# A change to a kernel

A Trainium2 kernel in Tile. Each change is traced through the code before it is run; then its result is given, and at the end why.

## The inputs

From the reference program:

~~~python
D_MODEL = 2048
BATCH = 1
SEQ = 256
DEPTH = 2
N_MIXERS = 2
N_ATTN_LAYERS = (DEPTH + N_MIXERS - 1) // N_MIXERS
N_RNN_LAYERS = DEPTH // N_MIXERS
GRID_W = 64
ROPE_THETA = 10000.0
HEAD_DIM = 128
N_Q_HEADS = D_MODEL // HEAD_DIM
N_KV_HEADS = 4
GQA_GROUP = N_Q_HEADS // N_KV_HEADS
Q_BLOCK = 128
ROPE_AXIS_DIM = HEAD_DIM // 2
ROPE_FREQS = ROPE_AXIS_DIM // 2
QKV_DIM = (N_Q_HEADS + 2 * N_KV_HEADS) * HEAD_DIM
D_RNN = D_MODEL
RNN_BLOCK_W = 256
RNN_BLOCKS = D_RNN // RNN_BLOCK_W
CONV_W = 4
CONV_LEFT = 2
CONV_RIGHT = CONV_W - 1 - CONV_LEFT
LRU_C = 8.0
D_FF = -(-8 * D_MODEL // (3 * 256)) * 256
EPS = 1e-6
kernel_name = "hybrid_axial_gqa_rglru_encoder"
_drawn_inputs = setup_inputs
def setup_inputs(seed: int = 0) -> dict:
    key = jax.random.key(seed)
    ks = jax.random.split(key, 24)
    f32 = jnp.float32
    def nrm(k, shape, fan_in):
        return jax.random.normal(k, shape, f32) * (fan_in ** -0.5)
    def small(k, shape, scale=0.01):
        return jax.random.normal(k, shape, f32) * scale
    u = jax.random.uniform(ks[15], (N_RNN_LAYERS, 2, D_RNN), f32, minval=0.9, maxval=0.999)
    s_lam = u ** (1.0 / LRU_C)
    rnn_lambda = jnp.log(s_lam) - jnp.log1p(-s_lam)
    return {
        "x": jax.random.normal(ks[0], (BATCH, SEQ, D_MODEL), f32),
        "norm_mix": 1.0 + small(ks[1], (DEPTH, D_MODEL), 0.02),
        "norm_ffn": 1.0 + small(ks[2], (DEPTH, D_MODEL), 0.02),
        "attn_w_qkv": nrm(ks[3], (N_ATTN_LAYERS, D_MODEL, QKV_DIM), D_MODEL),
        "attn_q_gain": 1.0 + small(ks[4], (N_ATTN_LAYERS, HEAD_DIM), 0.02),
        "attn_k_gain": 1.0 + small(ks[5], (N_ATTN_LAYERS, HEAD_DIM), 0.02),
        "attn_w_o": nrm(ks[6], (N_ATTN_LAYERS, N_Q_HEADS * HEAD_DIM, D_MODEL), N_Q_HEADS * HEAD_DIM),
        "rnn_w_in": nrm(ks[7], (N_RNN_LAYERS, D_MODEL, 2 * D_RNN), D_MODEL),
        "rnn_conv_w": nrm(ks[8], (N_RNN_LAYERS, CONV_W, D_RNN), CONV_W),
        "rnn_conv_b": small(ks[9], (N_RNN_LAYERS, D_RNN)),
        "rnn_w_a": nrm(ks[10], (N_RNN_LAYERS, 2, RNN_BLOCKS, RNN_BLOCK_W, RNN_BLOCK_W), RNN_BLOCK_W),
        "rnn_b_a": small(ks[11], (N_RNN_LAYERS, 2, D_RNN)),
        "rnn_w_i": nrm(ks[12], (N_RNN_LAYERS, 2, RNN_BLOCKS, RNN_BLOCK_W, RNN_BLOCK_W), RNN_BLOCK_W),
        "rnn_b_i": small(ks[13], (N_RNN_LAYERS, 2, D_RNN)),
        "rnn_lambda": rnn_lambda,
        "rnn_w_out": nrm(ks[14], (N_RNN_LAYERS, D_RNN, D_MODEL), D_RNN),
        "ffn_w_gate": nrm(ks[16], (DEPTH, D_MODEL, D_FF), D_MODEL),
        "ffn_w_up": nrm(ks[17], (DEPTH, D_MODEL, D_FF), D_MODEL),
        "ffn_w_down": nrm(ks[18], (DEPTH, D_FF, D_MODEL), D_FF),
    }
def setup_inputs(seed=0):
    import zlib
    import numpy as np
    out = dict(_drawn_inputs(seed))
    spreads = {}
    factors = {'norm_mix': 3.765,
     'norm_ffn': 2.669,
     'attn_q_gain': 8.0,
     'attn_k_gain': 8.0,
     'rnn_b_a': 44.938,
     'rnn_b_i': 32.626,
     'rnn_conv_b': 3.228}
    for name, (base, spread) in spreads.items():
        noise = np.random.default_rng([zlib.crc32(name.encode()), seed]).standard_normal(out[name].shape)
        drawn = base * np.exp(spread * noise) if base else spread * noise
        out[name] = __import__('jax').numpy.asarray(drawn.astype(out[name].dtype))
    for name, factor in factors.items():
        out[name] = (out[name] * factor).astype(out[name].dtype)
    return out
~~~

## The kernel

This version passes the check below.

~~~python
from contextlib import ExitStack
from functools import partial
import numpy as np
import concourse.bacc as bacc
import concourse.bass as bass
import concourse.tile as tile
from concourse import mybir
from concourse._compat import with_exitstack
from concourse.bass_utils import run_bass_kernel_spmd
F32 = mybir.dt.float32
F32R = mybir.dt.float32r
AF = mybir.ActivationFunctionType
ALU = mybir.AluOpType
AX = mybir.AxisListType
P = 128
S = 256
D = 2048
KT = D // P
NQ = 16
NKV = 4
GROUP = NQ // NKV
NBLK = 8
DFF = 5632
PARTS = [16, 14, 14]
HALF = 8
COMMON = {"ss", "sq", "nv", "nr", "rsq_t", "fg", "fu"}
EPS = 1e-6
LRU_C = 8.0
GRID_W = 64
GELU_C = 0.7978845608028654
PK = {}
_o = 0
for _n, _w in (
    ("norm_mix", 32), ("norm_ffn", 32), ("conv_w", 64), ("conv_b", 16),
    ("b_a", 32), ("b_i", 32), ("lam", 32), ("gains", 4),
):
    PK[_n] = _o
    _o += _w
PKW = _o
@with_exitstack
def trunk(ctx, tc, w, out):
    nc = tc.nc
    act, dve, pool, pe, sync = nc.scalar, nc.vector, nc.gpsimd, nc.tensor, nc.sync
    cst = ctx.enter_context(tc.tile_pool(name="cst", bufs=1))
    wp = ctx.enter_context(tc.tile_pool(name="wp", bufs=3))
    xp = ctx.enter_context(tc.tile_pool(name="xp", bufs=16))
    tp = ctx.enter_context(tc.tile_pool(name="tp", bufs=2))
    scope = [tp]
    ps_a = ctx.enter_context(tc.tile_pool(name="ps_a", bufs=4, space=bass.MemoryType.PSUM))
    ps_m = ctx.enter_context(tc.tile_pool(name="ps_m", bufs=4, space=bass.MemoryType.PSUM))
    uid = [0]
    def nm(s):
        uid[0] += 1
        return f"{s}_{uid[0]}"
    def tmp(tag, shape=(P, S), dt=F32, bufs=2):
        pl = tp if tag in COMMON else scope[-1]
        return pl.tile(list(shape), dt, tag=tag, name=nm(tag), bufs=bufs)
    def load_w(src, kt, pieces=1):
        parts = []
        for a in range(0, kt, HALF):
            n = min(HALF, kt - a)
            raw = wp.tile([P, HALF, P], F32, tag="raw", name=nm("raw"), bufs=6)
            hi = wp.tile([P, HALF, P], F32R, tag="hi", name=nm("hi"), bufs=5)
            lo = wp.tile([P, HALF, P], F32R, tag="lo", name=nm("lo"), bufs=5)
            for i in range(0, n, n // pieces):
                sl = slice(i, i + n // pieces)
                sync.dma_start(out=raw[:, sl, :], in_=src[:, a + i : a + sl.stop, :])
                act.copy(hi[:, sl, :], raw[:, sl, :])
                dve.tensor_tensor(lo[:, sl, :], raw[:, sl, :], hi[:, sl, :].bitcast(F32), ALU.subtract)
            parts += [(hi[:, i, :], lo[:, i, :]) for i in range(n)]
        return parts
    order = [(w["w_qkv"][h % 24], KT) for h in range(NQ, NQ + 24)]
    order += [(w["w_o"][j], KT) for j in range(KT)]
    def ffn_order(l):
        at = np.cumsum([0] + PARTS)
        units = [[(w[f"w_{m}{l}"][i], KT) for m in ("gate", "up")] for i in range(at[-1])]
        seq = units[: at[1]]
        for p, n in enumerate(PARTS):
            more = units[at[p + 1] : at[p + 2]] if p + 1 < len(PARTS) else []
            seq += more[:1] + [[(w[f"w_down{l}_{p}"][j], n) for j in range(KT)]] + more[1:]
        return sum(seq, [])
    order += ffn_order(0)
    for b in range(NBLK):
        order += [(w["w_in"][k + 2 * b + i], KT) for k in (0, KT) for i in range(2)]
    order += [(w["w_out"][j], KT) for j in range(KT)]
    order += ffn_order(1)
    loaded = []
    taken = [0]
    def chunk(ahead=1):
        n = taken[0]
        taken[0] += 1
        while len(loaded) < min(n + 1 + ahead, len(order)):
            loaded.append(load_w(*order[len(loaded)], pieces=1 if loaded else 2))
        got, loaded[n] = loaded[n], None
        return got
    clock = [0]
    waiting = []
    def later(delay, fn):
        waiting.append((clock[0] + delay, fn))
    def step():
        clock[0] += 1
        due = [i for i, (t, _) in enumerate(waiting) if t <= clock[0]]
        if due:
            waiting.pop(due[0])[1]()
    def flush():
        while waiting:
            waiting.pop(0)[1]()
    def new_acc():
        return ps_a.tile([P, 2 * S], F32, tag="acc", name=nm("acc"))
    def blocks(acc, wt, xs, k0, k1):
        for k in range(k0, k1):
            hi, lo = wt[k]
            pe.matmul(acc, hi, xs[k], start=(k == 0), stop=False)
            pe.matmul(acc[:, S:], lo, xs[k][:, :S], start=False, stop=(k == len(wt) - 1))
            step()
    def project(wt, xs):
        acc = new_acc()
        blocks(acc, wt, xs, 0, len(wt))
        return acc
    def project_sum(wt, xs):
        acc = new_acc()[:, :S]
        for k, (hi, lo) in enumerate(wt):
            pe.matmul(acc, hi, xs[k][:, :S], start=(k == 0), stop=False)
            pe.matmul(acc, hi, xs[k][:, S:], start=False, stop=False)
            pe.matmul(acc, lo, xs[k][:, :S], start=False, stop=(k == len(wt) - 1))
            step()
        return acc
    def evac(acc, tag):
        t = tmp(tag)
        act.copy(t, acc[:, S:])
        dve.tensor_tensor(t, acc[:, :S], t, ALU.add)
        return t
    def split(dst, src):
        dve.tensor_copy(dst[:, :S], src)
        dve.tensor_tensor(dst[:, S:], src, dst[:, :S].bitcast(F32), ALU.subtract)
    xq = [cst.tile([P, 4, S], F32, tag=f"x{k}", name=f"x{k}") for k in range(KT // 4)]
    x_sb = [xq[k // 4][:, k % 4, :] for k in range(KT)]
    pk = cst.tile([P, PKW], F32, tag="pk", name="pk")
    at = ctx.enter_context(ExitStack())
    ap = at.enter_context(tc.tile_pool(name="ap", bufs=2))
    scope.append(ap)
    cn = ap.tile([P, 2 * S + 2 * P], F32, tag="cn", name="cn", bufs=1)
    ones = cst.tile([P, P], F32, tag="ones", name="ones")
    eps_t = cst.tile([P, 1], F32, tag="eps", name="eps_t")
    act.dma_start(out=pk, in_=w["pk"])
    pool.memset(ones, 1.0)
    pool.memset(eps_t, EPS)
    rope_c, rope_s = cn[:, :S], cn[:, S : 2 * S]
    ident, perm = cn[:, 2 * S : 2 * S + P], cn[:, 2 * S + P :]
    def col(name, i):
        o = PK[name] + i
        return pk[:, o : o + 1]
    class Norm:
        def __init__(self, gname, gofs):
            self.g = (gname, gofs)
            self.xs = []
            self.ss = tmp("ss", bufs=1)
        def add(self, k):
            self.scale(k)
            self.square(k, pool)
        def scale(self, k):
            g = col(self.g[0], self.g[1] + k)
            t = xp.tile([P, 2 * S], F32R, tag="xg", name=nm("xg"), bufs=16)
            act.activation(t[:, :S], x_sb[k], AF.Copy, scale=g)
            dve.scalar_tensor_tensor(t[:, S:], x_sb[k], g, t[:, :S].bitcast(F32), ALU.mult, ALU.subtract)
            self.xs.append(t)
        def square(self, k, eng):
            sq = self.ss if k == 0 else tmp("sq", bufs=4)
            if eng is act:
                act.activation(sq, x_sb[k], AF.Square)
            else:
                eng.tensor_tensor(sq, x_sb[k], x_sb[k], ALU.mult)
            if k:
                pool.tensor_tensor(self.ss, self.ss, sq, ALU.add)
        def finish_later(self):
            later(5, self.finish)
        def finish(self):
            pst = ps_m.tile([P, 2 * S], F32, tag="pm", name=nm("pm"))
            pe.matmul(pst[:, :S], ones, self.ss, start=True, stop=True)
            self.v = tmp("nv", bufs=1)
            dve.tensor_scalar(self.v, pst[:, :S], 1.0 / D, EPS, ALU.mult, ALU.add)
            self.r = rsqrt(self.v, "nr")
    def rsqrt(v, tag):
        r = tmp(tag)
        t = tmp("rsq_t")
        table_act(t, v, AF.Ln)
        table_act(r, t, AF.Exp, scale=-0.5)
        dve.tensor_tensor(t, v, r, ALU.mult)
        dve.scalar_tensor_tensor(t, t, -0.5, r, ALU.mult, ALU.mult)
        dve.scalar_tensor_tensor(r, t, 1.5, r, ALU.add, ALU.mult)
        return r
    def add_residual(j, acc, norm):
        dve.tensor_tensor(x_sb[j], x_sb[j], acc[:, :S], ALU.add)
        dve.tensor_tensor(x_sb[j], x_sb[j], acc[:, S:], ALU.add)
        if norm is not None:
            norm.add(j)
    prev = [None]
    def table_op(i):
        if prev[0] is not None:
            tc.add_manual_dep(
                i.ins, prev[0].ins.name,
                mybir.DependencyInfo(mybir.DependencyClass.NoSync, mybir.DependencyReason.DATA),
                reason="activation tables",
            )
        prev[0] = i
    def table_act(*a, **k):
        table_op(act.activation(*a, **k))
    def ln_exp_tables():
        table_op(act.preload_act_table_set("natural_log_exp_and_others"))
    ln_exp_tables()
    n0 = Norm("norm_mix", 0)
    for i in range(4):
        sync.dma_start(out=xq[i], in_=w["x"][:, 4 * i : 4 * i + 4, :])
        if i == 0:
            first = chunk(0)
    for k in range(KT):
        n0.scale(k)
    for k in range(KT):
        n0.square(k, act if k % 2 else pool)
    act.dma_start(out=cn, in_=w["cn"])
    eb = ap.tile([P, S], F32, tag="eb", name="eb", bufs=1)
    def first_rms():
        n0.finish()
        dve.tensor_scalar(eb, n0.v, EPS, None, ALU.mult)
    acc0 = project(first, n0.xs)
    later(10, first_rms)
    rope = []
    for i, sc in ((0, float(P) ** -0.5), (2, 1.0)):
        c = ap.tile([P, S], F32, tag=f"rc{i}", name=f"rc{i}", bufs=1)
        s = ap.tile([P, S], F32, tag=f"rs{i}", name=f"rs{i}", bufs=1)
        dve.tensor_scalar(c, rope_c, col("gains", i), sc, ALU.mult, ALU.mult)
        dve.tensor_scalar(s, rope_s, col("gains", i + 1), sc, ALU.mult, ALU.mult)
        rope.append((c, s))
    def head_norm_rope(acc, tabs, dst, then=None, delay=6):
        c, s = tabs
        y = evac(acc, "hy")
        sq = tmp("hsq")
        act.activation(sq, y, AF.Square)
        a = tmp("ha")
        pool.tensor_tensor(a, y, c, ALU.mult)
        def stage():
            pst = ps_m.tile([P, 2 * S], F32, tag="pm", name=nm("pm"))
            pe.matmul(pst[:, :S], ones, sq, start=True, stop=True)
            pe.matmul(pst[:, S:], perm, y, start=True, stop=True)
            v = tmp("hv")
            dve.scalar_tensor_tensor(v, pst[:, :S], 1.0 / P, eb, ALU.mult, ALU.add)
            f = rsqrt(v, "hf")
            b = tmp("hb")
            dve.tensor_tensor(b, pst[:, S:], s, ALU.mult)
            pool.tensor_tensor(a, a, b, ALU.add)
            dve.tensor_tensor(dst, a, f, ALU.mult)
            if then:
                later(14, then)
        later(delay, stage)
    kT = [ap.tile([P, S], F32, tag=f"kT{h}", name=f"kT{h}", bufs=1) for h in range(NKV)]
    vt = [ap.tile([P, 2, P], F32, tag=f"vt{h}", name=f"vt{h}", bufs=1) for h in range(NKV)]
    for h in range(NKV):
        acc = project(chunk(), n0.xs) if h else acc0
        head_norm_rope(acc, rope[1], kT[h], delay=10 if h else 14)
    def value(h, acc):
        t = evac(acc, "hy")
        dve.tensor_tensor(t, t, n0.r, ALU.mult)
        def stage():
            pst = ps_m.tile([P, 2 * S], F32, tag="pm", name=nm("pm"))
            for a in range(2):
                pe.transpose(pst[:, a * P : (a + 1) * P], t[:, a * P : (a + 1) * P], ident)
            act.copy(vt[h][:].rearrange("p a d -> p (a d)"), pst[:, :S])
        later(9, stage)
    for h in range(NKV):
        value(h, project(chunk(), n0.xs))
    def attend(h, acc, dst):
        q = tmp("hq")
        g = h // GROUP
        def scores():
            sc = ps_m.tile([P, 2, S], F32, tag="pm", name=nm("pm"))
            for a in range(2):
                pe.matmul(sc[:, a, :], q[:, a * P : (a + 1) * P], kT[g], start=True, stop=True)
            mx = tmp("mx", (P, 2))
            dve.tensor_reduce(mx, sc, AX.X, ALU.max, negate=True)
            pr = tmp("pr", (P, 2, S))
            sm = tmp("sm", (P, 2))
            for a in range(2):
                table_act(pr[:, a, :], sc[:, a, :], AF.Exp, bias=mx[:, a : a + 1], accum_out=sm[:, a : a + 1])
            rs = tmp("rs", (P, 2))
            dve.reciprocal(rs, sm)
            for a in range(2):
                dve.tensor_scalar(pr[:, a, :], pr[:, a, :], rs[:, a : a + 1], None, ALU.mult)
            def turn():
                pt = ps_m.tile([P, 2, S], F32, tag="pm", name=nm("pm"))
                for b in range(2):
                    for a in range(2):
                        pe.transpose(pt[:, b, a * P : (a + 1) * P], pr[:, a, b * P : (b + 1) * P], ident)
                pT = tmp("pT", (P, 2, S))
                act.copy(pT, pt)
                def values():
                    po = ps_m.tile([P, 2 * S], F32, tag="pm", name=nm("pm"))
                    for b in range(2):
                        pe.matmul(po[:, :S], vt[g][:, b, :], pT[:, b, :], start=(b == 0), stop=(b == 1))
                    split(dst, po[:, :S])
                later(6, values)
            later(11, turn)
        head_norm_rope(acc, rope[0], q, scores)
    def act_tile():
        return xp.tile([P, 2 * S], F32R, tag="act", name=nm("act"), bufs=18)
    o_t = [act_tile() for _ in range(NQ)]
    for h in range(NQ):
        attend(h, project(chunk(h < NQ - 1), n0.xs), o_t[h])
    nf = Norm("norm_ffn", 0)
    head = [(new_acc(), chunk(1 - j)) for j in range(2)]
    for acc, wt in head:
        blocks(acc, wt, o_t, 0, 12)
    flush()
    at.close()
    scope.pop()
    for j in range(KT):
        if j < 2:
            acc, wt = head[j]
            blocks(acc, wt, o_t, 12, KT)
        else:
            acc = project(chunk(), o_t)
        add_residual(j, acc, nf)
    nf.finish_later()
    def ffn(l, norm, nxt):
        def unit(i):
            g = evac(project(chunk(), norm.xs), "fg")
            u = evac(project(chunk(), norm.xs), "fu")
            dve.tensor_tensor(g, g, norm.r, ALU.mult)
            pool.tensor_tensor(u, u, norm.r, ALU.mult)
            table_act(g, g, AF.Silu)
            dve.tensor_tensor(g, g, u, ALU.mult)
            h = act_tile()
            split(h, g)
            return h
        bounds = np.cumsum([0] + PARTS)
        hid = [unit(i) for i in range(PARTS[0])]
        for p, n in enumerate(PARTS):
            last = p == len(PARTS) - 1
            cur = hid
            hid = [] if last else [unit(bounds[p + 1])]
            for j in range(KT):
                acc = project(chunk(), cur)
                add_residual(j, acc, nxt if last else None)
                if last and nxt is None:
                    sync.dma_start(out=out[:, j, :], in_=x_sb[j])
            if not last:
                hid += [unit(i) for i in range(bounds[p + 1] + 1, bounds[p + 2])]
        if nxt is not None:
            nxt.finish_later()
    nr = Norm("norm_mix", KT)
    ffn(0, nf, nr)
    rt = ctx.enter_context(ExitStack())
    scope.append(rt.enter_context(tc.tile_pool(name="rp", bufs=2)))
    lam = pk[:, PK["lam"] : PK["lam"] + 32]
    cs = cst.tile([P, 32], F32, tag="cs", name="cs")
    ncs = cst.tile([P, 32], F32, tag="ncs", name="ncs")
    e, s, s2, q = (tmp(f"lr{i}", (P, 32), bufs=1) for i in range(4))
    dve.tensor_scalar(s, lam, -1.0, None, ALU.mult)
    dve.tensor_tensor(e, lam, s, ALU.max)
    table_act(e, e, AF.Exp, scale=-1.0)
    dve.tensor_scalar(s2, e, 2.0, None, ALU.add)
    dve.reciprocal(s2, s2)
    dve.tensor_tensor(e, e, s2, ALU.mult)
    dve.tensor_tensor(s2, e, e, ALU.mult)
    dve.tensor_scalar(q, s2, 2.0 / 15.0, 2.0 / 13.0, ALU.mult, ALU.add)
    for d in (11, 9, 7, 5, 3, 1):
        dve.tensor_tensor(q, q, s2, ALU.mult)
        dve.tensor_scalar(q, q, 2.0 / d, None, ALU.add)
    dve.tensor_tensor(q, q, e, ALU.mult)
    dve.scalar_tensor_tensor(q, s, 0.0, q, ALU.max, ALU.add)
    dve.tensor_scalar(cs, q, LRU_C, None, ALU.mult)
    dve.tensor_scalar(ncs, q, -LRU_C, None, ALU.mult)
    def conv_branch(ct):
        acc = project_sum(chunk(), nr.xs)
        b = tmp("cb", (P, S + 4))
        pool.memset(b[:, 0:2], 0.0)
        pool.memset(b[:, S + 2 : S + 4], 0.0)
        dve.tensor_tensor(b[:, 2 : S + 2], acc, nr.r, ALU.mult)
        xc = tmp("xc", bufs=4)
        act.activation(xc, b[:, 0:S], AF.Identity, bias=col("conv_b", ct), scale=col("conv_w", ct))
        for k in range(1, 4):
            dve.scalar_tensor_tensor(xc, b[:, k : k + S], col("conv_w", KT * k + ct), xc, ALU.mult, ALU.add)
        xs = tmp("xs", (P, 2 * S), F32R, bufs=3)
        split(xs, xc)
        return xc, xs
    def gelu_branch(ct):
        acc = project_sum(chunk(), nr.xs)
        y = tmp("fg")
        dve.tensor_tensor(y, acc, nr.r, ALU.mult)
        t = tmp("fu")
        pool.tensor_tensor(t, y, y, ALU.mult)
        pool.tensor_scalar(t, t, 0.044715, 1.0, ALU.mult, ALU.add)
        pool.tensor_tensor(t, t, y, ALU.mult)
        return y, t
    def load_gates(b, i):
        raw = tmp("graw", (P, HALF, P), bufs=1)
        hi = tmp("ghi", (P, HALF, P), F32R, bufs=1)
        lo = tmp("glo", (P, HALF, P), F32R, bufs=1)
        sync.dma_start(out=raw, in_=w["w_gates"][b, :, HALF * i : HALF * i + HALF, :])
        act.copy(hi, raw)
        pool.tensor_tensor(lo, raw, hi[:].bitcast(F32), ALU.subtract)
        return hi, lo
    class Block:
        def __init__(self, b):
            self.b = b
            self.gw = {}
            self.xcs, self.ys, self.gls = [], [], []
            self.gate, self.th, self.hs = {}, {}, {}
        def load(self, i):
            self.gw[i] = load_gates(self.b, i)
        def gelu(self):
            for y, t in self.ys:
                table_act(t, t, AF.Sigmoid, scale=2.0 * GELU_C)
                gl = tmp("gl")
                pool.tensor_tensor(gl, y, t, ALU.mult)
                self.gls.append(gl)
        def gates(self, g):
            b = self.b
            hi, lo = self.gw[g // 2]
            pst = ps_m.tile([P, 2 * S], F32, tag="pm", name=nm("pm"))
            for j in range(2):
                o = pst[:, j * S : (j + 1) * S]
                for k in range(2):
                    m = 4 * (g % 2) + 2 * k + j
                    x = self.xcs[k][1]
                    pe.matmul(o, hi[:, m, :], x[:, :S], start=(k == 0), stop=False)
                    pe.matmul(o, hi[:, m, :], x[:, S:], start=False, stop=False)
                    pe.matmul(o, lo[:, m, :], x[:, :S], start=False, stop=(k == 1))
            for j in range(2):
                bias = col("b_a" if g < 2 else "b_i", (g % 2) * KT + 2 * b + j)
                sg = tmp(f"sg{g}")
                table_act(sg, pst[:, j * S : (j + 1) * S], AF.Sigmoid, bias=bias)
                if g >= 2:
                    pool.tensor_tensor(sg, sg, self.xcs[j][0], ALU.mult)
                else:
                    self.th[g, j] = tmp("th", bufs=4)
                    c = g * KT + 2 * b + j
                    table_act(self.th[g, j], sg, AF.Tanh, scale=cs[:, c : c + 1])
                self.gate[g, j] = sg
        def decay(self, d, j):
            a, th, c = self.gate[d, j], self.th[d, j], d * KT + 2 * self.b + j
            table_act(a, a, AF.Exp, scale=ncs[:, c : c + 1])
            q = tmp("aq")
            pool.tensor_tensor(q, a, a, ALU.mult)
            dve.scalar_tensor_tensor(th, q, 1.0, th, ALU.add, ALU.mult)
        def scan(self, d, j):
            a, th = self.gate[d, j], self.th[d, j]
            table_act(th, th, AF.Sqrt)
            dve.tensor_tensor(th, th, self.gate[2 + d, j], ALU.mult)
            h = tmp("h")
            if d == 0:
                dve.tensor_tensor_scan(h, a, th, 0.0, ALU.mult, ALU.add)
            else:
                dve.tensor_tensor_scan(h[:, ::-1], a[:, ::-1], th[:, ::-1], 0.0, ALU.mult, ALU.add)
            self.hs[d] = h
            if d == 1:
                h = self.hs[0]
                pool.tensor_tensor(h, h, self.hs[1], ALU.add)
                pool.tensor_tensor(h, h, self.gls[j], ALU.mult)
                split(g_t[2 * self.b + j], h)
    g_t = [act_tile() for _ in range(KT)]
    units = [(d, j) for j in range(2) for d in range(2)]
    for b in range(NBLK):
        blk = Block(b)
        blk.xcs = [conv_branch(2 * b + i) for i in range(2)]
        blk.load(0)
        blk.ys = [gelu_branch(2 * b + i) for i in range(2)]
        tight = b == NBLK - 1
        at_ = (1, 2, 4, 14, 15, 16, 16, 16, 16, 18, 19, 20, 21) if tight else (1, 2, 5, 17, 20, 22, 24, 26, 28, 33, 38, 43, 48)
        work = [blk.gelu]
        work += [partial(blk.gates, g) for g in range(4)]
        work += [partial(blk.decay, *u) for u in units]
        work += [partial(blk.scan, *u) for u in units]
        for t, fn in zip(at_, work):
            later(t, fn)
        later(at_[2], partial(blk.load, 1))
    nf = Norm("norm_ffn", KT)
    head = [(new_acc(), chunk(1 - j)) for j in range(2)]
    for acc, wt in head:
        blocks(acc, wt, g_t, 0, KT - 2)
    flush()
    rt.close()
    scope.pop()
    for j in range(KT):
        if j < 2:
            acc, wt = head[j]
            blocks(acc, wt, g_t, KT - 2, KT)
        else:
            acc = project(chunk(), g_t)
        add_residual(j, acc, nf)
    nf.finish_later()
    ffn(1, nf, None)
def _tiles(a):
    k, n = a.shape
    return np.ascontiguousarray(a.reshape(k // P, P, n // P, P).transpose(2, 1, 0, 3))
def _feat(a):
    return a.reshape(-1, P).T
def _consts():
    f = np.float32
    nf = P // 4
    freqs = f(10000.0) ** (-np.arange(nf, dtype=f) / f(nf))
    p = np.arange(P)
    t = np.arange(S)
    axis, half, fr = p // 64, (p % 64) // 32, freqs[p % 32]
    pos = np.where(axis[:, None] == 0, (t // GRID_W)[None, :], (t % GRID_W)[None, :]).astype(f)
    ang = pos * fr[:, None]
    sgn = np.where(half == 0, f(-1.0), f(1.0))[:, None]
    eye = np.eye(P, dtype=f)
    return np.ascontiguousarray(np.concatenate([np.cos(ang), np.sin(ang) * sgn, eye, eye[p ^ 32]], 1).astype(f))
def kernel(**inp):
    inp = {k: np.asarray(v) for k, v in inp.items()}
    swap = np.arange(P) ^ 32
    gq, gk = inp["attn_q_gain"][0], inp["attn_k_gain"][0]
    pk = np.concatenate(
        [
            _feat(inp["norm_mix"]), _feat(inp["norm_ffn"]), _feat(inp["rnn_conv_w"][0]),
            _feat(inp["rnn_conv_b"][0]), _feat(inp["rnn_b_a"][0]), _feat(inp["rnn_b_i"][0]),
            _feat(inp["rnn_lambda"][0]), np.stack([gq, gq[swap], gk, gk[swap]], 1),
        ],
        1,
    )
    arr = {
        "x": np.ascontiguousarray(inp["x"][0].reshape(S, KT, P).transpose(2, 1, 0)),
        "pk": np.ascontiguousarray(pk),
        "cn": _consts(),
        "w_qkv": _tiles(inp["attn_w_qkv"][0]),
        "w_o": _tiles(inp["attn_w_o"][0]),
        "w_in": _tiles(inp["rnn_w_in"][0]),
        "w_out": _tiles(inp["rnn_w_out"][0]),
    }
    gates = np.concatenate([inp["rnn_w_a"][0], inp["rnn_w_i"][0]], 0)
    gates = gates.reshape(4, NBLK, 2, P, 2, P).transpose(1, 3, 0, 2, 4, 5)
    arr["w_gates"] = np.ascontiguousarray(gates).reshape(NBLK, P, 16, P)
    for l in range(2):
        arr[f"w_gate{l}"] = _tiles(inp["ffn_w_gate"][l])
        arr[f"w_up{l}"] = _tiles(inp["ffn_w_up"][l])
        r0 = 0
        for p, n in enumerate(PARTS):
            arr[f"w_down{l}_{p}"] = _tiles(inp["ffn_w_down"][l][r0 * P : (r0 + n) * P])
            r0 += n
    nc = bacc.Bacc("TRN2", target_bir_lowering=False, num_devices=1)
    w = {n: nc.dram_tensor(f"in_{n}_dram", a.shape, F32, kind="ExternalInput").ap() for n, a in arr.items()}
    out = nc.dram_tensor("out_0_dram", (P, KT, S), F32, kind="ExternalOutput").ap()
    with tile.TileContext(nc, schedule_with_timeline_sim=True) as tc:
        with tc.manual_schedule(engines={mybir.EngineType.PE}):
            trunk(tc, w, out)
    r = run_bass_kernel_spmd(nc, [{f"in_{n}_dram": a for n, a in arr.items()}], core_ids=[0])
    got = np.asarray(r.results[0]["out_0_dram"])
    return np.ascontiguousarray(got.transpose(2, 1, 0)).reshape(1, S, D)
~~~

## The check

Each version is built for the chip and then run in the instruction-level simulator with its race detector on. The run must end, and the outputs must be finite and agree with the reference within bounds. A version can fail by a data race, a semaphore race, a deadlock, NaN or inf, wrong values, a read of memory that it has not written, or a refusal by the build. The simulator fills memory that was never written with NaN and refuses most reads of bytes that still belong to an earlier tile. Tile gives a tile its slot at its first write; tiles of one tag take their slots in the order in which the code first writes them, while other ready work may be reordered; a deadlock over slots is found when the kernel is built.

## Change 1, to the kernel above

~~~diff
--- before.py
+++ after.py
@@ -28,6 +28,8 @@
 LRU_C = 8.0
 GRID_W = 64
 GELU_C = 0.7978845608028654
+WHEN = (20, 23, 24, 36, 39, 42, 46, 50, 54, 66, 67, 69, 71, 73)
+WHEN_LAST = (11, 13, 14, 22, 24, 27, 28, 29, 30, 33, 34, 35, 36, 37)
 PK = {}
 _o = 0
 for _n, _w in (
@@ -64,6 +66,9 @@
             lo = wp.tile([P, HALF, P], F32R, tag="lo", name=nm("lo"), bufs=5)
             for i in range(0, n, n // pieces):
                 sl = slice(i, i + n // pieces)
+                if pieces > 1:
+                    k = (a + i) // 4
+                    sync.dma_start(out=xq[k], in_=w["x"][:, 4 * k : 4 * k + 4, :])
                 sync.dma_start(out=raw[:, sl, :], in_=src[:, a + i : a + sl.stop, :])
                 act.copy(hi[:, sl, :], raw[:, sl, :])
                 dve.tensor_tensor(lo[:, sl, :], raw[:, sl, :], hi[:, sl, :].bitcast(F32), ALU.subtract)
@@ -80,8 +85,10 @@
             seq += more[:1] + [[(w[f"w_down{l}_{p}"][j], n) for j in range(KT)]] + more[1:]
         return sum(seq, [])
     order += ffn_order(0)
-    for b in range(NBLK):
-        order += [(w["w_in"][k + 2 * b + i], KT) for k in (0, KT) for i in range(2)]
+    for b in range(-1, NBLK):
+        xin = range(2 * b + 2, 2 * b + 4) if b + 1 < NBLK else []
+        yin = range(KT + 2 * b, KT + 2 * b + 2) if b >= 0 else []
+        order += [(w["w_in"][c], KT) for c in (*xin, *yin)]
     order += [(w["w_out"][j], KT) for j in range(KT)]
     order += ffn_order(1)
     loaded = []
@@ -173,7 +180,7 @@
             if k:
                 pool.tensor_tensor(self.ss, self.ss, sq, ALU.add)
         def finish_later(self):
-            later(5, self.finish)
+            later(10, self.finish)
         def finish(self):
             pst = ps_m.tile([P, 2 * S], F32, tag="pm", name=nm("pm"))
             pe.matmul(pst[:, :S], ones, self.ss, start=True, stop=True)
@@ -209,10 +216,7 @@
         table_op(act.preload_act_table_set("natural_log_exp_and_others"))
     ln_exp_tables()
     n0 = Norm("norm_mix", 0)
-    for i in range(4):
-        sync.dma_start(out=xq[i], in_=w["x"][:, 4 * i : 4 * i + 4, :])
-        if i == 0:
-            first = chunk(0)
+    first = chunk(0)
     for k in range(KT):
         n0.scale(k)
     for k in range(KT):
@@ -223,7 +227,7 @@
         n0.finish()
         dve.tensor_scalar(eb, n0.v, EPS, None, ALU.mult)
     acc0 = project(first, n0.xs)
-    later(10, first_rms)
+    later(20, first_rms)
     rope = []
     for i, sc in ((0, float(P) ** -0.5), (2, 1.0)):
         c = ap.tile([P, S], F32, tag=f"rc{i}", name=f"rc{i}", bufs=1)
@@ -256,7 +260,26 @@
     vt = [ap.tile([P, 2, P], F32, tag=f"vt{h}", name=f"vt{h}", bufs=1) for h in range(NKV)]
     for h in range(NKV):
         acc = project(chunk(), n0.xs) if h else acc0
-        head_norm_rope(acc, rope[1], kT[h], delay=10 if h else 14)
+        head_norm_rope(acc, rope[1], kT[h], delay=10 if h else 24)
+    lam = pk[:, PK["lam"] : PK["lam"] + 32]
+    cs = cst.tile([P, 32], F32, tag="cs", name="cs")
+    ncs = cst.tile([P, 32], F32, tag="ncs", name="ncs")
+    e, s, s2, q = (tmp(f"lr{i}", (P, 32), bufs=1) for i in range(4))
+    dve.tensor_scalar(s, lam, -1.0, None, ALU.mult)
+    dve.tensor_tensor(e, lam, s, ALU.max)
+    table_act(e, e, AF.Exp, scale=-1.0)
+    dve.tensor_scalar(s2, e, 2.0, None, ALU.add)
+    dve.reciprocal(s2, s2)
+    dve.tensor_tensor(e, e, s2, ALU.mult)
+    dve.tensor_tensor(s2, e, e, ALU.mult)
+    dve.tensor_scalar(q, s2, 2.0 / 15.0, 2.0 / 13.0, ALU.mult, ALU.add)
+    for d in (11, 9, 7, 5, 3, 1):
+        dve.tensor_tensor(q, q, s2, ALU.mult)
+        dve.tensor_scalar(q, q, 2.0 / d, None, ALU.add)
+    dve.tensor_tensor(q, q, e, ALU.mult)
+    dve.scalar_tensor_tensor(q, s, 0.0, q, ALU.max, ALU.add)
+    dve.tensor_scalar(cs, q, LRU_C, None, ALU.mult)
+    dve.tensor_scalar(ncs, q, -LRU_C, None, ALU.mult)
     def value(h, acc):
         t = evac(acc, "hy")
         dve.tensor_tensor(t, t, n0.r, ALU.mult)
@@ -321,15 +344,19 @@
         add_residual(j, acc, nf)
     nf.finish_later()
     def ffn(l, norm, nxt):
-        def unit(i):
+        def unit(i, last=False):
             g = evac(project(chunk(), norm.xs), "fg")
-            u = evac(project(chunk(), norm.xs), "fu")
             dve.tensor_tensor(g, g, norm.r, ALU.mult)
-            pool.tensor_tensor(u, u, norm.r, ALU.mult)
             table_act(g, g, AF.Silu)
-            dve.tensor_tensor(g, g, u, ALU.mult)
+            pool.tensor_tensor(g, g, norm.r, ALU.mult)
+            if last:
+                u = tmp("fu")
+                dve.tensor_tensor(u, project_sum(chunk(), norm.xs), g, ALU.mult)
+            else:
+                u = evac(project(chunk(), norm.xs), "fu")
+                dve.tensor_tensor(u, u, g, ALU.mult)
             h = act_tile()
-            split(h, g)
+            split(h, u)
             return h
         bounds = np.cumsum([0] + PARTS)
         hid = [unit(i) for i in range(PARTS[0])]
@@ -338,37 +365,22 @@
             cur = hid
             hid = [] if last else [unit(bounds[p + 1])]
             for j in range(KT):
-                acc = project(chunk(), cur)
-                add_residual(j, acc, nxt if last else None)
+                if last and j == KT - 1:
+                    dve.tensor_tensor(x_sb[j], x_sb[j], project_sum(chunk(), cur), ALU.add)
+                    if nxt is not None:
+                        nxt.add(j)
+                else:
+                    add_residual(j, project(chunk(), cur), nxt if last else None)
                 if last and nxt is None:
                     sync.dma_start(out=out[:, j, :], in_=x_sb[j])
             if not last:
-                hid += [unit(i) for i in range(bounds[p + 1] + 1, bounds[p + 2])]
+                hid += [unit(i, i == DFF // P - 1) for i in range(bounds[p + 1] + 1, bounds[p + 2])]
         if nxt is not None:
             nxt.finish_later()
     nr = Norm("norm_mix", KT)
     ffn(0, nf, nr)
     rt = ctx.enter_context(ExitStack())
     scope.append(rt.enter_context(tc.tile_pool(name="rp", bufs=2)))
-    lam = pk[:, PK["lam"] : PK["lam"] + 32]
-    cs = cst.tile([P, 32], F32, tag="cs", name="cs")
-    ncs = cst.tile([P, 32], F32, tag="ncs", name="ncs")
-    e, s, s2, q = (tmp(f"lr{i}", (P, 32), bufs=1) for i in range(4))
-    dve.tensor_scalar(s, lam, -1.0, None, ALU.mult)
-    dve.tensor_tensor(e, lam, s, ALU.max)
-    table_act(e, e, AF.Exp, scale=-1.0)
-    dve.tensor_scalar(s2, e, 2.0, None, ALU.add)
-    dve.reciprocal(s2, s2)
-    dve.tensor_tensor(e, e, s2, ALU.mult)
-    dve.tensor_tensor(s2, e, e, ALU.mult)
-    dve.tensor_scalar(q, s2, 2.0 / 15.0, 2.0 / 13.0, ALU.mult, ALU.add)
-    for d in (11, 9, 7, 5, 3, 1):
-        dve.tensor_tensor(q, q, s2, ALU.mult)
-        dve.tensor_scalar(q, q, 2.0 / d, None, ALU.add)
-    dve.tensor_tensor(q, q, e, ALU.mult)
-    dve.scalar_tensor_tensor(q, s, 0.0, q, ALU.max, ALU.add)
-    dve.tensor_scalar(cs, q, LRU_C, None, ALU.mult)
-    dve.tensor_scalar(ncs, q, -LRU_C, None, ALU.mult)
     def conv_branch(ct):
         acc = project_sum(chunk(), nr.xs)
         b = tmp("cb", (P, S + 4))
@@ -379,7 +391,7 @@
         act.activation(xc, b[:, 0:S], AF.Identity, bias=col("conv_b", ct), scale=col("conv_w", ct))
         for k in range(1, 4):
             dve.scalar_tensor_tensor(xc, b[:, k : k + S], col("conv_w", KT * k + ct), xc, ALU.mult, ALU.add)
-        xs = tmp("xs", (P, 2 * S), F32R, bufs=3)
+        xs = tmp("xs", (P, 2 * S), F32R, bufs=4)
         split(xs, xc)
         return xc, xs
     def gelu_branch(ct):
@@ -409,8 +421,9 @@
             self.gw[i] = load_gates(self.b, i)
         def gelu(self):
             for y, t in self.ys:
-                table_act(t, t, AF.Sigmoid, scale=2.0 * GELU_C)
+                table_act(t, t, AF.Tanh, scale=GELU_C)
                 gl = tmp("gl")
+                pool.tensor_scalar(t, t, 0.5, 0.5, ALU.mult, ALU.add)
                 pool.tensor_tensor(gl, y, t, ALU.mult)
                 self.gls.append(gl)
         def gates(self, g):
@@ -459,20 +472,23 @@
                 split(g_t[2 * self.b + j], h)
     g_t = [act_tile() for _ in range(KT)]
     units = [(d, j) for j in range(2) for d in range(2)]
-    for b in range(NBLK):
-        blk = Block(b)
-        blk.xcs = [conv_branch(2 * b + i) for i in range(2)]
-        blk.load(0)
-        blk.ys = [gelu_branch(2 * b + i) for i in range(2)]
-        tight = b == NBLK - 1
-        at_ = (1, 2, 4, 14, 15, 16, 16, 16, 16, 18, 19, 20, 21) if tight else (1, 2, 5, 17, 20, 22, 24, 26, 28, 33, 38, 43, 48)
-        work = [blk.gelu]
-        work += [partial(blk.gates, g) for g in range(4)]
-        work += [partial(blk.decay, *u) for u in units]
-        work += [partial(blk.scan, *u) for u in units]
-        for t, fn in zip(at_, work):
-            later(t, fn)
-        later(at_[2], partial(blk.load, 1))
+    blk = nxt = None
+    for b in range(-1, NBLK):
+        blk, nxt = nxt, Block(b + 1) if b + 1 < NBLK else None
+        if blk:
+            when = WHEN if nxt else WHEN_LAST
+            work = [partial(blk.gates, 0), partial(blk.gates, 1), partial(blk.load, 1)]
+            work += [partial(blk.gates, 2), partial(blk.gates, 3)]
+            work += [partial(blk.decay, *u) for u in units]
+            work += [blk.gelu]
+            work += [partial(blk.scan, *u) for u in units]
+            for t, fn in zip(when, work):
+                later(t, fn)
+        if nxt:
+            nxt.xcs = [conv_branch(2 * b + 2 + i) for i in range(2)]
+            later(WHEN[4] - 2 * KT if blk else 0, partial(nxt.load, 0))
+        if blk:
+            blk.ys = [gelu_branch(2 * b + i) for i in range(2)]
     nf = Norm("norm_ffn", KT)
     head = [(new_acc(), chunk(1 - j)) for j in range(2)]
     for acc, wt in head:
~~~

### Trace

1. Hunks in order.
   - New constants `WHEN` and `WHEN_LAST`, 14 entries each.
   - `load_w` issues the x DMAs into `xq` when `pieces > 1`.
   - `order` lists `w_in` chunks one block ahead.
   - `finish_later` goes from 5 to 10, `first_rms` from 10 to 20, the head-0 delay from 14 to 24.
   - The lambda block (`lr0..3`, `cs`, `ncs`) moves from the `rp` scope into `ap`.
   - `unit` applies `norm.r` after Silu and uses `project_sum` for unit 43. The last down column also uses `project_sum`.
   - `xs` goes from 3 to 4 slots.
   - The gelu uses Tanh plus a Pool `tensor_scalar`.
   - The recurrent loop is pipelined over blocks.

2. x loads: does every `xq` tile arrive exactly once? `first = chunk(0)` finds `loaded` empty, so `pieces=2`. KT=16 gives a=0 and 8, n=8, i=0 and 4, so `k = (a + i) // 4` is 0, 1, 2, 3. Each DMA fills one [P,4,S] tile. Every later `load_w` has `pieces=1`. `xq` is bound before the call and `n0.scale` reads after it. All four tiles have their writer.

3. Weight order. b=-1 lists columns 0,1. b=0 lists 2,3,16,17. b=6 lists 14,15,28,29. b=7 lists 30,31. Consumption is `conv_branch(2*b+2+i)` and then `gelu_branch(2*b+i)`: conv 0,1; conv 2,3 and gelu 0,1; and at b=7 gelu 14,15 alone. Each take meets its own weight, and the count stays 32.

4. Start-up timers. `project(first, ...)` brings the clock to 16, so `first_rms` is due at 36 and the head-0 stage at 40. Is `eb` written before `stage` reads it? Head 1 ends at 32 with its stage due at 42. Within head 2's project (33 to 48) come `first_rms` at 36, stage 0 at 40 and stage 1 at 42. `eb` is therefore emitted first.
   Slots of `hy` (2): head 2's `evac` at 48 needs head 0's tile, whose last reader is emitted at 40. Head 3's at 64 needs head 1's, last read at 42. `value(0)` comes at 80, after head 2's stage at 58. `n0.r` is set at 36, well before. No wait points forward.

5. Moved lambda block. `pk` is loaded before. Of the names `e, s, s2, q`, `s` rebinds a trunk variable, but `rope` has stored its tiles and the nested functions use their own locals. `cs` and `ncs` live in `cst`, so closing `ap` does not free them. The table operations stay chained in emission order.

6. Norm timing at 10. Each `finish_later` is followed by a 16-step project before `norm.r` is used: `unit(0)` in `ffn`, and `conv_branch(0)` for `nr`. The waiting list holds nothing else then, so `self.r` exists in time.

7. `unit` algebra: g = silu(g·r), then g·r, then u·g with u unscaled, which equals silu(g·r)·(u·r). The Pool operand `norm.r` is in SBUF. The last unit has i = 43 = 5632/128 − 1, reached in `range(31, 44)`; there DVE multiplies one PSUM input by one SBUF input, which is legal. `project_sum` forms hi·hi, hi·lo and lo·hi, the same three products as `project`. The j=15 residual adds one PSUM half holding that whole sum, then calls `nxt.add`. Values are kept.

8. Gelu: sigmoid(2cz) = 0.5 + 0.5·tanh(cz). Scale is `GELU_C`, and `t` is remapped on Pool before the product. Pool touches only SBUF, as the Trainium skill's PSUM page requires (GpSimd cannot access PSUM).

9. Pipelined loop, block b starting at clock T, 64 steps per middle trip. gates0 is at T+20, gates1 23, load1 24, gates2 36, gates3 39, decays 42 to 54, gelu 66, scans 67 to 73. The next `load(0)` is queued at T+32 with delay 7, so it is also due at 39. `due[0]` takes the earlier entry, gates3, and the load runs at 40. Does a load overwrite gate weights still needed? `ghi`/`glo` have one slot: load1 follows gates1, and next load0 follows gates3. Closed. Block 0's load0 has delay 0 and fires at the first step of trip 0, before gates0.

10. Does `gelu` run before `ys` is set? `ys` is assigned at T+64, gelu fires at T+66. Last trip: two gelu branches end at T+32, gelu at 33. Closed both ways.

11. Slot cycles. `xs` and `xc` (4): block b+1's two tiles are written during T..T+32 while block b's two remain live until gates3 at T+39. Block b+2 writes from T+64. Three `xs` slots would have blocked; four do not. `sg0..3` and `th` are last read at T+73, and rewritten from T+84. On the last trip block 6's scans end at T+9, gates0 at T+11. `fg`/`fu` from block b are read at T+66, rewritten at T+112, or at T+80 before the last trip. `gl` is last read at T+73 and next written with the following gelu, no earlier than T+97.

12. `g_t` reads: `head` reads indices 0..13 from T+32 of the last trip. Block 6's are written by T+9. Indices 14 and 15 are written by scans at 35 and 37, or by `flush`, before `blocks(..., KT - 2, KT)`. `rt.close()` follows `flush`.

13. Space, bytes per partition, padded to 32. `cst`: 16384+992+512+32+256 = 18176. `wp`: 65536. `xp`: 32768+36864 = 69632. `tp`: 14336. Together 167680. `rp`: cb 2112, xc 4096, xs 8192, gate weights 12288, gl 2048, sg 8192, th 4096, aq 2048, h 2048 = 45120. Sum 212800. The Trainium skill's SBUF page gives about 208 KiB (224−16 KiB), so at most 192 remain. `ap`: 39104 plus 512 of `lr` gives 207296 in all. The move of `lr` out of `rp` is what makes `xs` fit. A builder constant beyond 192 bytes would refuse it; no printed line shows one.

14. PSUM: `project_sum` uses `acc[:, :S]` of a full-bank tile; stages inserted mid-chain write `ps_m` banks. The bank-wide clearing that the skill's PSUM page describes therefore does not reach an open group.

15. Weighing: no ordering, value or slot fault was met. The riskiest access is the reuse of `xs` and gate-weight slots across blocks, closed by `bufs=4` and by gates3 preceding the next `load(0)` in `waiting`. The residual doubt is the margin of at most 192 bytes. The forecast is a pass.

Verdict before the run: it passes the check (chance of passing: 83 in 100).

### Result

The version passed the check.

## Why change 1 passed

A near version deadlocked:

~~~text
DeadlockException: Deadlock detected!
Tile sg0_2342_13034 (needed by I-13035, InstActivation from kernel.py::214) is waiting for a slot of tag 'sg0' of pool 'rp' (bufs=2); all of that tag's slots are held by sg0_2288_12725, sg0_2290_12729.
Tile fg_2366_13181 (needed by I-13182, InstTensorTensor from kernel.py::400) is waiting for a slot of tag 'fg' of pool 'tp' (bufs=2); all of that tag's slots are held by fg_2321_12921, fg_2332_12996.
Tile hi_2406_13409 (needed by I-13412, InstTensorCopy from kernel.py::73) is waiting for a slot of tag 'hi' of pool 'wp' (bufs=5); all of that tag's slots are held by hi_2372_13194, hi_2384_13273, hi_2387_13279, hi_2400_13397, hi_2403_13403.
[cut]
~~~

From that version to this one:

~~~diff
--- before.py
+++ after.py
@@ -29,6 +29,6 @@
 GRID_W = 64
 GELU_C = 0.7978845608028654
-WHEN = (20, 23, 24, 36, 39, 42, 46, 50, 54, 67, 68, 71, 74, 77)
-WHEN_LAST = (2, 4, 5, 14, 16, 20, 22, 24, 26, 33, 34, 36, 38, 40)
+WHEN = (20, 23, 24, 36, 39, 42, 46, 50, 54, 66, 67, 69, 71, 73)
+WHEN_LAST = (11, 13, 14, 22, 24, 27, 28, 29, 30, 33, 34, 35, 36, 37)
 PK = {}
 _o = 0
~~~

The easiest place to break is the hand-over from block 6 to block 7, because `sg0` has two slots. `gates(0)` of the new block writes two `sg0` tiles, while the old pair stays held until `scan(0, 0)` and `scan(0, 1)` read it. `table_op` chains every table activation in emission order. A Sigmoid emitted before the old scans therefore waits for a slot, while the scans' Sqrt stands behind that Sigmoid.

The near version does this. `WHEN` puts block 6's gelu at 67 and its scans at 68, 71, 74, 77, and a trip has 64 steps, so they fall at 3, 4, 7, 10, 13 of the last trip. Its `WHEN_LAST` starts `gates(0)` at 2. The message names `sg0`, needed by an InstActivation, with both slots held: line 214 is the activation in `table_act`, and counting the names that `nm` gives makes `sg0_2342` the first of block 7, at step 2 of the last trip, and the two holders block 6's pair. The stuck `fg` (freed by the gelu at 3) and `hi` are likely consequences.

Here the gelu and scans fall at 2, 3, 5, 7, 9, and `gates(0)` waits until 11, so the old `sg0` readers are emitted first. In middle trips 77 was already below 64 + 20 = 84. The rule, that tiles of a tag wait for a free slot, comes from the message; the ordering chain comes from `table_op`. The near version has no program, so nothing reaches a chip.

The trace in hindsight. The forecast was right. Step 11 decided it: "block 6's scans end at T+9, gates0 at T+11" is exactly the gap that the near version lacks. The step left out the `table_op` chain that turns a late scan into a deadlock, and step 15 ranked `xs` and the gate weights as riskiest instead. One false phrase, in step 11: "Block b+2 writes from T+64" is the trip start; its first `xs` follows a 16-step `project_sum`, at T+80, so the conclusion stands. "Three `xs` slots would have blocked" was not run; the code shows a wait for gates3 at T+39, and no cycle. The space sums recount to 212800 and 207296 bytes, and the pass settles the doubt of step 13 over the margin.

To carry over. When delayed stages overlap across loop trips and activations are chained in emission order, compute for each trip pair, the shortened last one included, whether the old block's last readers of a tag are emitted before the new block's first activation that writes it.
